# A change to a kernel

A Trainium2 kernel in raw Bass. Each change is traced through the code before it is run; then its result is given, and at the end why.

## The inputs

From the reference program:

~~~python
D_MODEL = 1024
BATCH = 1
SEQ = 256
DEPTH = 1
PLE_DIM = 256
D_FF = 2816
N_HEADS = 8
N_KV_HEADS = 2
HEAD_DIM = 64
HEADS_PER_GROUP = N_HEADS // N_KV_HEADS
NSA_WIDTH = N_HEADS * HEAD_DIM
KV_WIDTH = N_KV_HEADS * HEAD_DIM
S5_WIDTH = D_MODEL - NSA_WIDTH
S5_GROUP = 16
S5_GROUPS = S5_WIDTH // S5_GROUP
S5_STATE = 64
CMP_LEN = 32
CMP_STRIDE = 16
CMP_HIDDEN = 256
SEL_BLOCK = 64
SEL_TOPK = 16
WINDOW = 512
Q_BLOCK = 128
ROPE_THETA = 10000.0
RMS_EPS = 1e-6
NEG = -1e30
BIG = 1e9
IN_COLS = NSA_WIDTH + 6 * KV_WIDTH + 3 * N_HEADS + S5_WIDTH
DEPTH_2 = 2
CTX_LEN = 256
GRID_W = 64
N_BRANCH = 3
BRANCH_W = D_MODEL // 2
RET_HEADS = 4
RET_DK = BRANCH_W // RET_HEADS
DIFF_HEADS = 4
DIFF_DV = BRANCH_W // DIFF_HEADS
DIFF_DQK = DIFF_DV // 2
MLP_GROUPS = 4
MLP_GW = BRANCH_W // MLP_GROUPS
CHUNK = 128
RET_CHUNK = 128
ROPE_BASE = 10000.0
EPS = 1e-6
KV_SIZES = (BRANCH_W, BRANCH_W, BRANCH_W, BRANCH_W)
REST_SIZES = (BRANCH_W,) * 7 + (N_BRANCH * D_MODEL,)
def setup_inputs(seed=0):
    out = dict(first_inputs(seed))
    for name, value in second_inputs(seed + 1).items():
        if name != "x":
            out[name + "_2"] = value
    return out
def setup_inputs(seed=0):
    import zlib
    import numpy as np
    out = dict(_drawn_inputs(seed))
    spreads = {}
    factors = {'norm_mix': 3.14,
     'cmp_pe_k': 8.0,
     'cmp_pe_v': 2.784,
     's5_a_re': 8.0,
     's5_a_im': 2.718,
     's5_log_dt': 2.754,
     's5_b_re': 3.87,
     's5_b_im': 3.838,
     's5_c_re': 3.842,
     's5_c_im': 3.794,
     's5_b_glu': 8.0,
     'norm_ffn2': 2.827,
     'norm_ple': 6.127,
     'g_post_2': 2.675,
     'diff_lambda_q_2': 4.123,
     'diff_lambda_k_2': 8.0}
    for name, (base, spread) in spreads.items():
        noise = np.random.default_rng([zlib.crc32(name.encode()), seed]).standard_normal(out[name].shape)
        drawn = base * np.exp(spread * noise) if base else spread * noise
        out[name] = jnp.asarray(drawn.astype(out[name].dtype))
    for name, factor in factors.items():
        out[name] = (out[name] * factor).astype(out[name].dtype)
    return out
~~~

## The kernel

This version passes the check below. Parts that the changes do not touch are left out, as marked.

~~~python
from contextlib import ExitStack
import numpy as np
import concourse.bass as bass
from concourse import mybir
ACT = mybir.ActivationFunctionType
ALU = mybir.AluOpType
AX_X = mybir.AxisListType.X
F32 = mybir.dt.float32
F32R = mybir.dt.float32r
I32 = mybir.dt.int32
BF16 = mybir.dt.bfloat16
P = 128
AREA = 25472
D = 1024
KT = D // P
T = 256
# ... lines 17 to 106 left out
BANK_USES = (
    [(("lags",), "act")] + [(("u", j), "act") for j in range(4)] + [(("kc",), "act"), (("vc",), "act")]
# ... lines 109 to 168 left out
def two_block_kernel(nc, stream, mod_stream, cond, pack, pack2, bs_rows, x_in, ctx_in, out):
    with ExitStack() as es:
# ... lines 171 to 303 left out
        ps = es.enter_context(nc.psum_tensor("ps", [P, 8 * 512], F32))
        def bank(b, a=0, n=512):
            return ps[:, 512 * b + a:512 * b + a + n]
# ... lines 307 to 318 left out
        squares_ready = sem("squares_ready")
        sumsq_ready = sem("sumsq_ready")
        rstd_ready = sem("rstd_ready")
# ... lines 322 to 325 left out
        resid_ready = sem("resid_ready")
# ... lines 327 to 330 left out
        S = {}
        def s(name):
            if name not in S:
                S[name] = sem(name)
            return S[name]
# ... lines 336 to 367 left out
        def _(sp):
# ... lines 369 to 373 left out
            for st in range(2):
                sp.dma_start(cond_silu(st), cond[:, st]).then_inc(s("cond_loaded"), 16)
            for m in range(2):
                load_mod(sp, m, first=True)
            sp.dma_start(bsrow[:, :], bs_rows).then_inc(block1_loaded, 16)
            rounds = NU // RING
            with sp.Fori(1, rounds) as r:
                for u in range(RING):
                    sp.wait_ge(units_multiplied, RING * r + (u + 1 - RING))
                    sp.dma_start(ring[:, u, :], stream[RING * r + u]).then_inc(unit_loaded[u], 16)
            for u in range(rounds * RING, NU):
                sp.wait_ge(units_multiplied, u + 1 - RING)
                sp.dma_start(ring[:, u % RING, :], stream[u]).then_inc(unit_loaded[u % RING], 16)
            sp.wait_ge(resid_ready, RESID_BLOCK2 + LAYERS * KT - KT // 2)
            sp.dma_start(out[:, 0:KT // 2, :], h[:, 0:KT // 2, :]).then_inc(stored, 16)
            sp.wait_ge(resid_ready, RESID_BLOCK2 + LAYERS * KT)
            sp.dma_start(out[:, KT // 2:KT, :], h[:, KT // 2:KT, :]).then_inc(stored, 16)
            sp.wait_ge(stored, 32)
        @block.tensor
        def _(pe):
            def unit(name, rounds=0):
                u = UNIT[name]
                pe.wait_ge(unit_loaded[u % RING], 16 * (u // RING + 1) + 16 * rounds)
                return ring[:, u % RING, :]
            def split_unit(name, body=0):
                who, count = LOW[name]
                pe.wait_ge(lo_ready[who], count + body)
                return w_parts(name)
            def exact(dst, weights, wcols, x, xcols, start, stop, x_stationary=False):
                for n, (a, b) in enumerate(((0, 0), (0, 1), (1, 0))):
                    w_, x_ = weights[a][wcols], x[b][xcols]
                    if x_stationary:
                        w_, x_ = x_, w_
                    m = pe.matmul(dst, w_, x_, start=(start and n == 0), stop=(stop and n == 2), skip_group_check=True)
                return m
            all_p, all_t = slice(0, P), slice(0, T)
            def sumsq(n, tokens=T, at=0, b=7, tiles=range(KT)):
                for k in tiles:
                    if n == 3:
                        pe.wait_ge(s("ctx_squares"), k + 1)
                    else:
                        pe.wait_ge(squares_ready, KT * (n if n < 3 else n - 1) + k + 1)
                    src = (sq if n < 6 else sq2)[:, k, at:at + tokens]
                    m = pe.matmul(bank(b, 0, tokens), c("ones"), src, start=(k == 0), stop=(k == KT - 1), skip_group_check=True)
                    if k == KT - 1:
                        m.then_inc(sumsq_ready, 1)
            def ffn(tag, n_norm, n_ffn):
                sumsq(n_norm, T)
                if tag == "ffn2":
                    sumsq(3, T, T, 6)
                def first_up():
                    wts = [split_unit((tag, w, 0)) for w in ("w1", "w3")]
                    for k in range(KT):
                        pe.wait_ge(normed_ready, NORMED[n_norm] + k + 1)
                        for half in range(2):
                            m = exact(bank(4, T * half, T), wts[half], (all_p, slice(P * k, P * k + P)),
                                      hn, (all_p, k, slice(0, T)), k == 0 and half == 0, k == KT - 1)
                            if k == KT - 1:
                                m.then_inc(units_multiplied, 1)
                def up(f, body=0):
                    for half, w in enumerate(("w1", "w3")):
                        wt = split_unit((tag, w, f), body)
                        for k in range(KT):
                            m = exact(bank(4 + f % 4, T * half, T), wt, (all_p, slice(P * k, P * k + P)),
                                      hn, (all_p, k, slice(0, T)), k == 0 and half == 0, k == KT - 1)
                        m.then_inc(units_multiplied, 1)
                def down(f, body=0, hidden=0):
                    wt = split_unit((tag, "w2", f), body)
                    pe.wait_ge(hidden_ready, FT * n_ffn + f + 1 + hidden)
                    for j in range(KT):
                        m = exact(bank(j // 2, T * (j % 2), T), wt, (all_p, slice(P * j, P * j + P)),
                                  hid, (all_p, f % 4, all_t), f == 0 and j % 2 == 0, f == FT - 1)
                    m.then_inc(units_multiplied, 1)
                first_up()
                up(1)
                down(0)
                with pe.Fori(0, (FT - 2) // 4) as it:
                    for f in range(1, 5):
                        up(f + 1, 12 * it)
                        down(f, 12 * it, 4 * it)
# ... lines 454 to 460 stand in the diff
                    bank_free(pe, name)
                for k in range(KT):
                    pe.wait_ge(sem_, counts[k])
                    for name, wt in zip(names, wts):
                        m = exact(bank(BANK[name][0], 0, tokens), wt, (all_p, slice(P * k, P * k + P)),
                                  hn, (all_p, k, slice(0, tokens)), k == 0, k == KT - 1)
                        if k == KT - 1:
                            m.then_inc(units_multiplied, 1)
            def project(name, tokens=T, cols=None, kt=KT, src=None):
                split = name in SPLIT
                wt = split_unit(name) if split else unit(name)
                bank_free(pe, name)
                b = BANK[name][0]
                for k in range(kt):
                    if split:
                        m = exact(bank(b, 0, tokens), wt, (all_p, slice(P * k, P * k + P)), hn, (all_p, k, slice(0, tokens)),
                                  k == 0, k == kt - 1)
                    else:
                        m = pe.matmul(bank(b, 0, tokens), wt[:, P * k:P * k + P], src[:, k, 0:tokens],
                                      start=(k == 0), stop=(k == kt - 1))
                m.then_inc(units_multiplied, 1)
            def turn_input(k):
                if k == 0:
                    pe.wait_ge(s("decay_ready"), 1)
                if k >= 2:
                    pe.wait_ge(s("bt_copied"), k - 1)
                for part in range(2):
                    for j in range(4):
                        m = pe.transpose(bank(4 + 2 * (k % 2) + part, P * j, P), bpow[k][:, part, P * j:P * j + P], c("ident"))
                m.then_inc(s("bt_turned"), 1)
            def lags():
                bank_free(pe, ("lags",))
                b = BANK["lags",][0]
                for j in range(4):
                    for part in range(2):
                        for r in range(4):
                            i = 4 * j + r
                            m = pe.matmul(ps[32 * r:32 * r + 32, 512 * b + 96 * j:512 * b + 96 * j + 96],
                                          bpow[0][:, part, 32 * i:32 * i + 32], cpow[:, i, part, 0:96],
                                          start=(part == 0), stop=(part == 1), skip_group_check=True)
                m.then_inc(s("lags_made"), 1)
            def s5_in(j):
                if j == 0:
                    pe.wait_ge(s("bt_copied"), 4)
                else:
                    pe.wait_ge(s("s5_prod"), j)
                wait_taken(pe, ("u", j))
                for part in range(2):
                    for q in range(CH):
                        for r in range(4):
                            rows = slice(32 * r, 32 * r + 32)
                            o = bank(4 + r, NC * part, NC)
                            w = bT[rows, q, part, P * j:P * j + P]
                            if q == 0:
                                m = pe.matmul(o, w, uT[rows, j, 0, :], start=True, stop=False, skip_group_check=True)
                            else:
                                m = pe.matmul(o[:, 1:NC], w, uT[rows, j, CH - q, 0:NC - 1], start=False, stop=(q == CH - 1),
                                              skip_group_check=True)
                m.then_inc(s("s5_bu"), 1)
            def s5_out(j):
                bank_free(pe, ("s5y", j))
                if j == 0:
                    wait_taken(pe, ("lags",))
                b = BANK["s5y", j][0]
                pe.wait_ge(s("s5_state"), j + 1)
                x = quad[j % 2][0]
                for t in range(CH):
                    for part in range(2):
                        for r in range(4):
                            pe.matmul(ps[32 * r:32 * r + 32, 512 * b + NC * t:512 * b + NC * t + NC],
                                      cpow[:, 4 * j + r, part, 32 * t:32 * t + 32], x[:, part, r, :],
                                      start=(t == 0 and part == 0), stop=(t == 0 and part == 1), skip_group_check=True)
                for t in range(1, CH):
                    for q in range(1, t + 1):
                        m = pe.matmul(bank(b, NC * t, NC), lag[:, t - q, j, :], uT[:, j, q, :], start=False, stop=(q == t),
                                      skip_group_check=True)
                m.then_inc(s("s5_y"), 1)
            rotations = [[6], [0, 1], [2, 3], [4, 5]]
            turned_tiles = [("kc",), ("q", 1), ("q", 3), ("kw",)]
            def rotate(n):
                bank_free(pe, ("rot", n))
                wait_taken(pe, turned_tiles[n])
                for h_, z in enumerate(rotations[n]):
                    m = pe.matmul(bank(BANK["rot", n][0], T * h_, T), c("rot64"), zq[:, z, :], start=(h_ == 0), stop=True,
                                  skip_group_check=True)
                m.then_inc(s("rotated"), 1)
            def project_gates(cc_):
                wt = split_unit(("vg", cc_))
                for tt in range(2):
                    if cc_ == 0:
                        bank_free(pe, ("vg", tt))
                    for k in range(3 * cc_, min(3 * cc_ + 3, KT)):
# ... lines 553 to 562 stand in the diff
            turn_input(3)
            project(("kc",))
            project(("vc",))
            s5_in(0)
            project(("q", 0))
            rotate(0)
            project(("q", 1))
            project(("q", 2))
            rotate(1)
            project(("q", 3))
            project(("ks",))
            s5_out(0)
            s5_in(1)
            project(("kw",))
            rotate(2)
            project_gates(0)
            rotate(3)
            project_gates(1)
            s5_out(1)
            s5_in(2)
            project_gates(2)
            s5_out(2)
            s5_in(3)
            for cc_ in range(4):
                wts = [unit((tag, cc_)) for tag in ("cmpk", "cmpv")]
                if cc_ == 0:
                    pe.wait_ge(s("blk_ready"), 2)
                    for tag in ("cmpk", "cmpv"):
                        bank_free(pe, (tag,))
                for lp in range(4 * cc_, 4 * cc_ + 4):
                    for kv, tag in enumerate(("cmpk", "cmpv")):
                        m = pe.matmul(ps[32 * kv:32 * kv + 32, 512 * BANK[tag,][0]:512 * BANK[tag,][0] + 256],
                                      blk[:, kv, 32 * lp:32 * lp + 32], wts[kv][:, 256 * (lp % 4):256 * (lp % 4) + 256],
                                      start=(lp == 0), stop=(lp == 15), skip_group_check=True)
                        if lp % 4 == 3:
                            m.then_inc(units_multiplied, 1)
            s5_out(3)
            def scores(p):
                j, br = p // 2, p % 2
                if p == 0:
                    pe.wait_ge(masks_ready, 2)
                    pe.wait_ge(s("roped"), 4)
                if p < 2:
                    pe.wait_ge(s("s5_prod"), 4)
                else:
                    pe.wait_ge(s("exps"), 4 * (p - 1))
                rows = [slice(HD * g, HD * g + HD) for g in range(2)]
                o = [bank(4 + 2 * (p % 2) + g) for g in range(2)]
                for g in range(2):
                    pe.matmul(o[g][:, 0:P], zq[rows[g], j, 0:P], zq[rows[g], 4 + br, 0:P], start=True, stop=False, skip_group_check=True)
                for g in range(2):
                    pe.matmul(o[g][:, P:3 * P], zq[rows[g], j, P:2 * P], zq[rows[g], 4 + br, 0:2 * P],
                              start=False, stop=False, skip_group_check=True)
                for g in range(2):
                    pe.matmul(o[g][:, 0:P], idb[:, :], negc[:, :], start=False, stop=True, skip_group_check=True)
                    m = pe.matmul(o[g][:, 2 * P:3 * P], idb[:, :], negc[:, :], start=False, stop=True, skip_group_check=True)
                m.then_inc(s("scored"), 1)
            def turn(p):
                if p == 0:
                    wait_taken(pe, ("cscore",))
                    wait_taken(pe, ("cprob",))
                pe.wait_ge(s("probs"), p + 1)
                if p >= 1:
                    pe.wait_ge(s("pt_ready"), p)
                for g in range(2):
                    for n in range(3):
                        m = pe.transpose(bank(g, P * n, P), ex[:, p % 3, g, P * n:P * n + P], c("ident"))
                m.then_inc(s("turned"), 1)
            def weigh(p):
                j, br = p // 2, p % 2
                pe.wait_ge(s("pt_ready"), p + 1)
                if br == 0 and j >= 2:
                    pe.wait_ge(s("o_taken"), j - 1)
                o = bank(2 + j % 2, 0, T)
                for tt in range(2):
                    for g in range(2):
                        vv = P * br + HD * g
                        m = pe.matmul(o[HD * g:HD * g + HD, P * tt:T], vtok[:, tt, vv:vv + HD],
                                      pt[:, p % 2, g, 2 * P * tt:2 * P + P * tt], start=(br == 0 and tt == 0), stop=False,
                                      skip_group_check=True)
# ... lines 643 to 714 left out
            for cc_ in range(2):
                wt = unit(("plew", cc_))
                for j in range(4):
                    if j % 2 == 0:
                        b = BANK["plew", 2 * cc_ + j // 2][0]
                        if cc_ == 0 and j == 0:
                            pe.wait_ge(resid_ready, 8)
                        if cc_ == 1 and j == 0:
                            sumsq(4)
# ... lines 724 to 729 left out
            for j in range(2, KT):
                project(("pleg", j))
                if j >= 3:
                    sumsq(5, 2 * T, tiles=[j - 3])
# ... lines 734 to 750 left out
            sumsq(5, 2 * T, tiles=range(KT - 3, KT))
# ... lines 752 to 894 left out
            for l in range(LAYERS):
# ... lines 896 to 904 left out
                else:
                    for j in range(LATE_HALF, KT - 1):
                        merged_context(j)
                    sumsq(7, b=5)
# ... lines 909 to 914 left out
                    for j in range(4):
                        project2(("rq", l, j), l, T)
                        if j == 0:
                            sumsq(8, T, T, 6)
# ... lines 919 to 979 left out
                def merged_sum(at, k):
# ... lines 981 to 986 left out
                    if k == KT - 1:
                        m.then_inc(sumsq_ready, 1)
# ... lines 989 to 997 left out
                for j in range(2, KT):
# ... lines 999 to 1006 left out
                    else:
                        sumsq(6 + 3 * l, tok, tiles=[j - 2])
# ... lines 1009 to 1011 left out
                else:
                    sumsq(6 + 3 * l, tok, tiles=(KT - 2, KT - 1))
        @block.scalar
        def _(act):
# ... lines 1016 to 1026 left out
            def root(n, src, tokens, sumsq_sem, count, width, done, col=0):
                if sumsq_sem is not None:
                    act.wait_ge(sumsq_sem, count)
                link(act.activation(lnr[:, col:col + tokens], src, ACT.Ln, bias=eps[:, 0:1], scale=1.0 / width))
                act.activation(rstd[:, col:col + tokens], lnr[:, col:col + tokens], ACT.Exp, scale=-0.5).then_inc(done, 1)
# ... lines 1032 to 1035 left out
                if n >= HI:
                    act.wait_ge(units_multiplied, UNIT[SPLIT_UNITS[n - HI]] + 1 + body)
                w = UNIT_WIDTH(name)
                act.activation(w_parts(name)[0][:, 0:w], ring[:, u % RING, 0:w], ACT.Copy).then_inc(hi_ready, 1)
                done[0] = n + 1
                late = u - UNIT["dk", 0, 3] + LATE_MOD
                if LATE_MOD + 3 <= late < MODS:
                    load_late_mod(act, late)
            def high_parts(count):
                for n in range(done[0], min(done[0] + count, len(SPLIT_UNITS))):
                    high_part(SPLIT_UNITS[n])
            def prepare(name):
                upto = sum(1 for v in SPLIT_UNITS if UNIT[v] <= UNIT[name]) + 2
                while done[0] < min(upto, len(SPLIT_UNITS)) and UNIT[SPLIT_UNITS[done[0]]] <= UNIT[name] + 3:
                    high_parts(1)
            def ffn(tag, n):
                def gate(f, count):
                    act.wait_ge(units_multiplied, count)
                    act.activation(sil[:, f % 4, :], bank(4 + f % 4, 0, T), ACT.Silu).then_inc(silu_ready, 1)
                def gated_high(f, count):
                    act.wait_ge(s("gated"), count)
                    act.activation(hid[0][:, f % 4, :], sil[:, f % 4, :], ACT.Copy).then_inc(s("hid_high"), 1)
                base = SPLIT[tag, "w1", 0]
                m0 = FFN_MODS[n]
                part = lambda m, body=0: high_part(SPLIT_UNITS[base + m], body)
                part(3)
                gate(0, UNIT[tag, "w3", 0] + 1)
                if n == 1:
                    load_mod(act, m0 + 1)
                part(4)
                gated_high(0, FT * n + 1)
                if n == 0:
                    for f in range(1, FT - 1):
                        part(3 * f + 2)
                        gate(f, UNIT[tag, "w3", f] + 1)
                        part(3 * f + 3)
                        gated_high(f, f + 1)
                        if f <= 4:
                            load_mod(act, f + 1)
                        elif f % 3 == 0:
                            load_mod(act, f // 3 + 4)
                        part(3 * f + 4)
                        if f == 4:
                            act.wait_ge(s("angle_ready"), 1)
                            act.activation(s5v[:, 7:9, :], s5v[:, 5:7, :], ACT.Sin, scale=TWO_PI).then_inc(s("angle_sin"), 1)
                else:
                    with act.Fori(0, (FT - 2) // 4) as it:
                        for f in range(1, 5):
                            part(3 * f + 2, 12 * it)
                            gate(f, UNIT[tag, "w3", f] + 1 + 12 * it)
                            part(3 * f + 3, 12 * it)
                            gated_high(f, FT * n + f + 1 + 4 * it)
                            load_mod(act, m0 + f + 1, 4 * it)
                            part(3 * f + 4, 12 * it)
                part(FU - 1)
                gate(FT - 1, UNIT[tag, "w3", FT - 1] + 1)
                gated_high(FT - 1, FT * n + FT)
            def take(name, dst, func=ACT.Copy, tokens=T, unit=None, **kw):
                prepare(unit or name)
                product(act, *(unit or name))
                act.activation(dst, bank(BANK[name][0], 0, tokens), func, **kw).then_inc(act_evac, 1)
            def hn_high(n):
                for k in range(KT):
                    act.wait_ge(s("norm_full"), KT * n + k + 1)
                    act.activation(hn[0][:, k, 0:T], sq[:, k, 0:T], ACT.Copy).then_inc(s("hn_high"), 1)
            act.wait_ge(consts_loaded, 16 * NC_DMAS)
            act.wait_ge(s("eps_set"), 1)
            root_table()
            squares(0, h, consts_loaded, [16 * NC_DMAS] * KT)
            high_parts(2)
            root(0, bank(7, 0, T), T, sumsq_ready, 1, D, rstd_ready)
            hn_high(0)
            high_parts(1)
            act.wait_ge(s("cond_loaded"), 32)
            for st in range(2):
                act.activation(cond_silu(st), cond_silu(st), ACT.Silu).then_inc(cs_ready, 1)
            ffn("ffn1", 0)
            act.wait_ge(s("turns_ready"), 1)
            act.activation(costab[:, :, :], costab[:, :, :], ACT.Sin, scale=TWO_PI)
            act.activation(sintab[:, :, :], sintab[:, :, :], ACT.Sin, scale=TWO_PI).then_inc(s("tables_ready"), 1)
# ... lines 1116 to 1122 stand in the diff
                prepare(("u", j))
                product(act, "u", j)
                act.activation(uT[:, j, :, :], bank(BANK["u", j][0], 0, T).rearrange("p (c r) -> p r c", r=CH), ACT.Copy)\
                    .then_inc(act_evac, 1)
            def copy_turned(k):
                act.wait_ge(s("bt_turned"), k + 1)
                b = 4 + 2 * (k % 2)
                act.activation(bT[:, k, :, :].rearrange("p a b -> p (a b)"), ps[:, 512 * b:512 * b + 1024], ACT.Copy)\
                    .then_inc(s("bt_copied"), 1)
            copy_turned(0)
            act.wait_ge(s("lags_made"), 1)
            act.wait_ge(s("lag_cleared"), 1)
            for r in range(4):
                rows = slice(32 * r, 32 * r + 32)
                m = act.activation(lag[rows, :, :, 32 * r:32 * r + 32],
                                   bank(BANK["lags",][0], 0, 384)[rows, :].rearrange("p (j l o) -> p l j o", j=4, l=CH - 1), ACT.Copy)
            m.then_inc(act_evac, 1)
            take_input(0)
            load_mod(act, EARLY_MODS + 1)
            take_input(1)
            copy_turned(1)
            take_input(2)
            load_mod(act, EARLY_MODS + 2)
            take_input(3)
            copy_turned(2)
            copy_turned(3)
            take(("kc",), zq[:, 6, :])
            load_mod(act, EARLY_MODS + 3)
            take(("vc",), vcT)
            take(("q", 0), zq[:, 0, :])
            load_mod(act, EARLY_MODS + 4)
            take(("q", 1), zq[:, 1, :])
            def fill(kv, src):
                bv = blk[:, kv, :].rearrange("p (l g c) -> p c g l", l=16, g=2)
                sv = src.rearrange("p (c l two) -> p c l two", l=8, two=2)
                for g in range(2):
                    for par in range(2):
                        for half in range(2):
                            m = act.activation(bv[HD * par:HD * par + HD, 0:NCMP, g, 8 * half:8 * half + 8],
                                               sv[HD * g:HD * g + HD, half:half + NCMP, :, par], ACT.Copy)
                m.then_inc(s("blk_filled"), 1)
            act.wait_ge(s("blk_cleared"), 2)
            wait_taken(act, ("vc",))
            fill(1, vcT)
            take(("q", 2), zq[:, 2, :])
            take(("q", 3), zq[:, 3, :])
            take(("ks",), zq[:, 4, :])
            act.wait_ge(s("roped"), 1)
            fill(0, zq[:, 6, :])
            take(("kw",), zq[:, 5, :])
            prepare(("vg", 2))
            product(act, "vg", 2)
            for tt in range(2):
                b = BANK["vg", tt][0]
                act.activation(gates[:, tt, :], bank(b, 256, 24), ACT.Sigmoid)
                act.activation(vtok[:, tt, :], bank(b, 0, 280), ACT.Copy).then_inc(act_evac, 1)
            for kv, tag in enumerate(("cmpk", "cmpv")):
                product(act, tag, 3)
                rows = slice(32 * kv, 32 * kv + 32)
                act.activation(gelu_rows[rows, :], bank(BANK[tag,][0], 0, 256)[rows, :], ACT.Gelu_apprx_tanh).then_inc(act_evac, 1)
            for j in range(4):
                wait_taken(act, ("s5y", j))
                act.activation(yg[:, j, :], yg[:, j, :], ACT.Gelu_apprx_tanh).then_inc(s("gelu_ready"), 1)
            act.wait_ge(s("cmp_turned"), 1)
            act.activation(ghid.rearrange("p k (h c) -> p k h c", h=2), bank(BANK["turn",][0], 0, P).rearrange("p (h k c) -> p k h c", h=2, k=2),
                           ACT.Copy).then_inc(act_evac, 1)
            act.wait_ge(s("kcmp"), 1)
            for g in range(2):
                m = act.activation(kbd[HD * g:HD * g + HD, 16 * g:16 * g + 16], bank(BANK["kcmp",][0], 0, 16)[HD * g:HD * g + HD, :],
                                   ACT.Copy)
            m.then_inc(act_evac, 1)
            for j in range(4):
                take(("glu", j), sg[:, j, :], ACT.Sigmoid, unit=("glu", j // 2), bias=c("b_glu", j, j + 1))
            act.wait_ge(s("cmp_shifted"), 1)
            act.activation(cex, csc, ACT.Exp, scale=HD ** -0.5).then_inc(s("cmp_exp"), 1)
            for step in range(12):
                if step < 8:
                    act.wait_ge(s("maxes"), step + 1)
                    st = stat[:, step % 3, :]
                    for g in range(2):
# ... lines 1203 to 1239 left out
            root(2, bank(7, 0, T), T, sumsq_ready, 3, D, rstd_ready)
            hn_high(2)
            root(3, bank(6, 0, T), T, sumsq_ready, 4, D, s("ctx_rstd"), T)
# ... lines 1243 to 1246 left out
            squares(4, h, resid_ready, [4 + k // 2 + 1 for k in range(KT)])
# ... lines 1248 to 1251 left out
            root(4, bank(7, 0, T), T, sumsq_ready, 5, D, rstd_ready)
# ... lines 1253 to 1265 left out
            for j in range(KT + 2):
# ... lines 1267 to 1270 left out
                if j >= 2:
                    k = j - 2
                    act.wait_ge(resid_ready, 8 + k + 1)
                    act.activation(sq[:, k, 0:T], h[:, k, :], ACT.Square)
                    act.activation(sq[:, k, T:2 * T], h[:, k, :], ACT.Square, scale=c("g_final", k, k + 1)).then_inc(squares_ready, 1)
            act.wait_ge(sumsq_ready, 6)
            link(act.activation(lnr[:, 0:T], bank(7, 0, T), ACT.Ln, bias=eps[:, 0:1], scale=1.0 / D))
            act.activation(aux[:, 8, 0:T], lnr[:, 0:T], ACT.Exp, scale=-1.0).then_inc(s("final_square"), 1)
            act.activation(rstd[:, 0:T], lnr[:, 0:T], ACT.Exp, scale=-0.5).then_inc(rstd_ready, 1)
            act.wait_ge(rstd_ready, 5)
            act.wait_ge(s("final_mean"), 1)
            link(act.activation(lnr[:, 0:T], aux[:, 8, T:2 * T], ACT.Ln, bias=eps[:, 0:1], scale=1.0 / D))
# ... lines 1283 to 1285 left out
            def diff(l, step):
# ... lines 1287 to 1302 left out
                if 2 <= step <= nd + 1 and DIFF[l][step - 2][2] == 1:
# ... lines 1304 to 1306 left out
                    root(0, bank(7, T, T), T, s("head_ss"), k + 1, P, s("head_rstd"))
# ... lines 1308 to 1321 left out
            def ret(l, step):
# ... lines 1323 to 1334 left out
                if 2 <= step <= nr + 1:
# ... lines 1336 to 1340 left out
                    root(0, bank(4 + (n + 1) % 2, 0, T), T, s("ret_ss"), n + 1, P, s("ret_rstd"))
# ... lines 1342 to 1358 left out
            for l in range(LAYERS):
# ... lines 1360 to 1377 left out
                else:
                    def new_squares(tiles):
                        for k in tiles:
                            act.wait_ge(resid_ready, RESID_BLOCK2 + k + 1)
# ... lines 1382 to 1390 left out
                    root(7, bank(5, 0, T), T, sumsq_ready, 8, D, s("x_rstd"))
                    modulated_high(1, 0, {5: ("dq", l, 0)})
                    take_context(KT - 1)
                    root(6, bank(7, T, T), T, sumsq_ready, 9, D, s("out_rstd"), T)
# ... lines 1395 to 1406 left out
                    root(8, bank(6, 0, T), T, sumsq_ready, 10, D, s("ctx_rstd"), T)
# ... lines 1408 to 1504 left out
                root(6, bank(7, 0, T), T, sumsq_ready, (7, 11)[l], D, s("out_rstd"))
# ... lines 1506 to 1511 left out
        def _(dve):
# ... lines 1513 to 1518 left out
            def norm(n, gain):
                dve.wait_ge(rstd_ready, n + 1)
# ... lines 1521 to 1593 left out
            def scan_decays():
                link(dve.tensor_copy(scan_decay, along(R4)))
                dve.memset(scan_decay[:, :, 0:1], 0.0).then_inc(s("decay_ready"), 1)
# ... lines 1597 to 1605 left out
            def final_norm():
                for k in range(KT):
                    stt(h[:, k, :], h[:, k, :], c("g_final", k, k + 1), rstd[:, 0:T], ALU.mult, ALU.mult).then_inc(resid_ready, 1)
            def ffn(tag, n):
# ... lines 1610 to 1663 left out
                for m in range(4):
                    hh = h[:, 2 * m:2 * m + 2, :].rearrange("p a b -> p (a b)")
                    stt(hh, bank(m), 0.5, hh, ALU.mult, ALU.add).then_inc(resid_ready, 1)
# ... lines 1667 to 1699 left out
            def states_scan(j):
# ... lines 1701 to 1704 left out
                dve.wait_ge(s("decay_ready"), 1)
# ... lines 1706 to 1870 left out
            for j in range(KT):
                wait_taken(dve, ("pleg", j))
                link(tt_(plg[:, j, :], plg[:, j, :], pwp[:, j, :], ALU.mult))
                tt_(h[:, j, :], h[:, j, :], plg[:, j, :], ALU.add).then_inc(resid_ready, 1)
# ... lines 1875 to 1880 left out
            dve.wait_ge(rstd_ready, 5)
# ... lines 1882 to 1975 left out
            for l in range(LAYERS):
# ... lines 1977 to 2118 left out
                add_out(l, 0, h, resid_ready, range(KT))
# ... lines 2120 to 2233 left out
def weight_stream(a):
# ... lines 2235 to 2239 left out
    for tag in ("ffn1", "ffn2"):
        w1, w3 = tiles(a[tag + "_w1"][0]), tiles(a[tag + "_w3"][0])
        w2 = a[tag + "_w2"][0].reshape(FT, P, D)
# ... lines 2243 to 2248 left out
    q = w[:, 0:512].reshape(D, 2, 4, HD).transpose(0, 2, 1, 3).reshape(D, 512)
# ... lines 2250 to 2254 left out
    gate = w[:, at[6]:at[6] + 24].reshape(D, 2, 4, 3).transpose(0, 3, 2, 1).reshape(D, 24)
# ... lines 2256 to 2268 left out
    wout = np.concatenate([wout[0:512].reshape(2, 4, HD, D).transpose(1, 0, 2, 3).reshape(512, D), wout[512:]], axis=0)
# ... lines 2270 to 2355 left out
def kernel(**inputs):
# ... lines 2357 to 2377 left out
    return np.ascontiguousarray(y.transpose(1, 0, 2).reshape(D, T).T)[None]
~~~

## The check

Each version is built for the chip and then run in the instruction-level simulator with its race detector on. The run must end, and the outputs must be finite and agree with the reference within bounds. A version can fail by a data race, a semaphore race, a deadlock, NaN or inf, wrong values, a read of memory that it has not written, or a refusal by the build. The simulator fills memory that was never written with NaN and refuses most reads of bytes that still belong to an earlier tile. The race detector takes semaphore waits and drains, with what follows from them, as order. Queue order serves between TensorE's matmuls and transposes, except in the row-tile case below; on another engine it does not order a compute instruction's write after an earlier compute instruction's read, whatever the distance. It also counts as data races, when nothing orders them, two engines on one PSUM bank and 32-partition quadrant, reads included; two matmuls from different row tiles of one tiling mode into one bank and quadrant; and two Pool instructions in which different Q7 cores both read or both write the same 16 partitions, the cores being counted from each operand's start partition. A wait on an engine's compute instruction covers its earlier compute instructions. Most reads of SBUF or PSUM bytes last written under another tensor's name are refused, padding included.

## Change 1, to the kernel above

~~~diff
--- before.py
+++ after.py
@@ -454,7 +454,6 @@
                 down(FT - 1)
             pe.wait_ge(consts_loaded, 16 * NC_DMAS)
             ffn("ffn1", 0, 0)
-            sumsq(1, T)
             def project_pair(names, tokens, sem_, counts):
                 wts = [split_unit(name) for name in names]
                 for name in names:
@@ -553,10 +552,14 @@
                         m = exact(bank(BANK["vg", tt][0], 0, 280), wt, (all_p, slice(280 * (k - 3 * cc_), 280 * (k - 3 * cc_) + 280)),
                                   hn, (all_p, k, slice(P * tt, P * tt + P)), k == 0, k == KT - 1, x_stationary=True)
                 m.then_inc(units_multiplied, 1)
+            pe.wait_ge(resid_ready, 1)
+            pe.wait_ge(s("decay_ready"), 1)
+            lags()
+            pe.wait_ge(resid_ready, 2)
+            sumsq(1, T, b=1)
             turn_input(0)
-            lags()
+            turn_input(1)
             project_pair([("u", 0), ("u", 1)], T, normed_ready, [NORMED[1] + k + 1 for k in range(KT)])
-            turn_input(1)
             project(("u", 2))
             project(("u", 3))
             turn_input(2)
@@ -1116,7 +1119,7 @@
             root_table()
             high_parts(2)
             squares(1, h, resid_ready, [k // 2 + 1 for k in range(KT)])
-            root(1, bank(7, 0, T), T, sumsq_ready, 2, D, rstd_ready)
+            root(1, bank(1, 0, T), T, sumsq_ready, 2, D, rstd_ready)
             hn_high(1)
             high_parts(1)
             def take_input(j):
~~~

### Trace

1. The diff, hunk by hunk.
 - PE, after `ffn("ffn1", 0, 0)`: `sumsq(1, T)` on default bank 7 is removed.
 - PE, after the helpers: adds waits `resid_ready` 1 and `decay_ready` 1, moves `lags()` ahead, then adds wait `resid_ready` 2 and `sumsq(1, T, b=1)` into bank 1 columns 0:256. `turn_input(0)` and `turn_input(1)` (banks 4,5 and 6,7) follow, and `turn_input(1)` now precedes `project_pair`.
 - ACT: `root(1, ...)` reads `bank(1, 0, T)` instead of bank 7.

2. Is bank 1 free of the FFN when the sum starts? `down` writes `bank(j // 2, T * (j % 2), T)`, banks 0 to 3. DVE drains them with `stt(hh, bank(m), 0.5, hh, ...).then_inc(resid_ready, 1)`: m=0 gives 1, m=1 gives 2, m=3 gives 4. These counts match ACT's `squares(1, h, resid_ready, [k // 2 + 1 ...])`, whose first value is 1. Wait 2 covers the bank 1 read. The k=0 matmul also waits `squares_ready` at 8+0+1 = 9, k=3 at 12, k=7 at 16. Closed by `pe.wait_ge(resid_ready, 2)`.

3. Could the sum wait for ever on squares? ACT squares depend on DVE's residual adds and on `high_parts(2)`, which follow the finished FFN units. None of them waits for `lags_made`. ACT waits for `lags_made` only after `root(1)`, `hn_high(1)` and `copy_turned(0)`, and PE issues lags, sum and turn 0 without waiting on those. No cycle arises there.

4. Does lags run too early in its bank? Formerly the complete sum preceded it, so all four residual reads were finished. Now only `resid_ready` 1, bank 0, is guaranteed. `("lags",)` stands first in `BANK_USES`; the assignment of numbers is in left-out lines. A first entry in bank 0 fits the wait of 1, and DVE may then read banks 1 to 3 while PE writes bank 0. The printed code does not prove that number; another bank would be a race, or an overwrite by the sum if it were bank 1. This stays a residual risk.

5. Are lags' operands ready? It reads `bpow[0]` and `cpow`. In the old order `turn_input(0)` waited `decay_ready` just before; the new explicit wait replaces it. The old sum also implied later DVE and ACT work. The increment sits on the last memset of `scan_decays`, after a copy from `along(R4)`, and a wait on it covers earlier DVE instructions. The writers of the powers are left out, so this closes only as far as those writes precede that memset on DVE, or DVE has waited for them before it.

6. Can the early wait on `decay_ready` deadlock? If DVE called `scan_decays` after `norm(1)`, DVE would wait `rstd_ready` 2, needing the sum, which now sits behind the wait. The call site is left out. The angle work, `angle_ready` and `angle_sin`, is placed at f == 4 of ffn1 on ACT, which points to preparation during the FFN. No printed line shows a cycle.

7. Does `turn_input(1)` overwrite live banks 6 and 7? It has no `bt_copied` wait, since k < 2. The last FFN users are f=18 in bank 6 and f=19 in bank 7; f=21 uses bank 5. `down(f)` waits `hidden_ready` for each f, so ACT's Silu and DVE's gate reads are past. The sum that once lived in bank 7 until `root(1)` is gone to bank 1. That move is what makes the early turn safe. Its operand `bpow[1]` is again under `decay_ready`.

8. Is bank 1 reused before ACT reads it? The next PE writes to banks 0 to 3 come from `project_pair`. Its matmuls wait `normed_ready`, which follows DVE's `rstd_ready` wait, which follows the Exp, which follows the linked Ln read of bank 1. The turns stay in banks 4 to 7. Closed even if `("u", 0)` owns bank 1.

9. Later turns: `turn_input(2)` waits `bt_copied` 1, ACT's `copy_turned(0)`; `turn_input(3)` waits 2. ACT does `copy_turned(1)` after `take_input(1)`, and units u0, u1 are issued before turn 2. ACT's evacuation order is unchanged: lag copy first, then the inputs, so `bank_free` counts still match. `sumsq_ready` still reaches 2 by the second sum.

10. Operand rules: `ones` matmuls into bank 1 take 256 fp32 columns of one bank, and lags uses full K rows with column tiles at 32r, so no row-tile conflict appears. Each group's `start` clears bits only, not finished data, by the Trainium skill's PSUM page.

11. Forecast: no fault follows from printed lines. The unproved points are the lags bank number, the writers of the powers and the place of `scan_decays`. The riskiest new access is the sum in bank 1, closed by `pe.wait_ge(resid_ready, 2)` before it and the `normed_ready` chain after it. A pass is expected.

Verdict before the run: it passes the check (chance of passing: 82 in 100).

### Result

The version passed the check. It also gave the right result on a Trainium2 chip.

## Why change 1 passed

A near version failed with a data race:

~~~text
PsumBankConflict: PSUM bank conflict (core 0): PE WRITE(ps) and the earlier DVE READ(ps) both use PSUM bank 3, partitions 0-31, and nothing orders them: the earlier instruction is DVE instruction #202 and engine PE is only synchronized with DVE instructions through #199.
[cut]
~~~

From that version to this one:

~~~diff
--- before.py
+++ after.py
@@ -556,5 +556,6 @@
             pe.wait_ge(s("decay_ready"), 1)
             lags()
-            sumsq(1, T, b=3)
+            pe.wait_ge(resid_ready, 2)
+            sumsq(1, T, b=1)
             turn_input(0)
             turn_input(1)
@@ -1119,5 +1120,5 @@
             high_parts(2)
             squares(1, h, resid_ready, [k // 2 + 1 for k in range(KT)])
-            root(1, bank(3, 0, T), T, sumsq_ready, 2, D, rstd_ready)
+            root(1, bank(1, 0, T), T, sumsq_ready, 2, D, rstd_ready)
             hn_high(1)
             high_parts(1)
~~~

The easiest break is the first matmul of the new sum, which overwrites an FFN accumulator bank. DVE empties banks 0 to 3 with `stt(hh, bank(m), 0.5, hh, ALU.mult, ALU.add).then_inc(resid_ready, 1)`, so bank m is free only at `resid_ready` m + 1.

The sum's own wait at k=0 is `squares_ready` 9. ACT's square of tile 0 waited for `resid_ready` 1 only. The near version wrote bank 3 with just that cover. Its message says PE was synchronized with DVE "through #199" while #202 read bank 3. Instruction #202 is likely the m=3 `stt` and #199 the m=0 one, three earlier, which fits a count of 1.

Here `pe.wait_ge(resid_ready, 2)` covers m=1, and `sumsq(1, T, b=1)` writes that bank. ACT's `root(1, bank(1, 0, T), ...)` reads it after `sumsq_ready` 2. `project_pair` waits for `normed_ready`, downstream of that root. Leaving bank 7 also lets `turn_input(1)`, which writes banks 6 and 7 with no `bt_copied` wait, go early.

The rule that two engines on one bank and quadrant need an order comes from the message and from the Trainium skill's PSUM page.

The trace in hindsight. Step 2 decided it: wait 2 matches the m=1 read of bank 1. Steps 7 and 8 close the turns and the later reuse.

Step 4 is false in "another bank would be a race": the FFN readers of banks 4 to 7 had finished. In bank 4 or 5 there would be no race but wrong values, since `turn_input(0)` would overwrite the lags result before ACT copies it, which it does only after `copy_turned(0)`. In bank 6 or 7 there would be a race, but with ACT's copy of the lags, which nothing orders against `turn_input(1)`. Banks 1 to 3 would race with only `resid_ready` 1 awaited.

Steps 4, 5 and 6 rested on left-out lines: the bank of `("lags",)`, the writers of the powers, and the call of `scan_decays`. The pass settles that no race, unwritten read or deadlock arises from them in this version, but does not print the bank number.

To carry over. When a PSUM result is moved into a bank that another engine empties in a counted loop, check that the writer's first matmul waits for that bank's own count, not just for the input tile's count.
